# A change to a kernel

A Trainium2 kernel in Tile. Each change is traced through the code before it is run; then its result is given, and at the end why.

## The inputs

From the reference program:

~~~python
D_MODEL = 2048
BATCH = 1
SEQ = 1024
DEPTH = 1
D_MIX = D_MODEL
SB_HEADS = 8
SB_HEAD_DIM = 128
SB_WIDTH = SB_HEADS * SB_HEAD_DIM
DF_HEADS = 8
DF_QK_DIM = 64
DF_V_DIM = 2 * DF_QK_DIM
DF_WIDTH = DF_HEADS * DF_V_DIM
ROPE_DIM = DF_QK_DIM // 4
ROPE_THETA = 500000.0
PLE_DIM = 256
Q_BLOCK = 128
NORM_EPS = 1e-6
SUBLN_EPS = 1e-5
LAMBDA_STD = 0.1
IN_SIZES = (SB_WIDTH, SB_WIDTH, SB_WIDTH, SB_WIDTH,
            DF_HEADS * 2 * DF_QK_DIM, DF_HEADS * 2 * DF_QK_DIM,
            DF_WIDTH, DF_WIDTH)
IN_COLS = sum(IN_SIZES)
kernel_name = "hybrid_stickbreak_diffattn_ple"
_drawn_inputs = setup_inputs
def setup_inputs(seed: int = 0) -> dict:
    key = jax.random.key(seed)
    ks = jax.random.split(key, 16)
    f32 = jnp.float32
    nrm = lambda k, shape, scale: jax.random.normal(k, shape, f32) * scale
    return {
        "x": nrm(ks[0], (BATCH, SEQ, D_MODEL), 1.0),
        "p": nrm(ks[1], (DEPTH, BATCH, SEQ, PLE_DIM), 1.0),
        "norm_mix_g": 1.0 + nrm(ks[2], (DEPTH, D_MODEL), 0.02),
        "w_in": nrm(ks[3], (DEPTH, D_MODEL, IN_COLS), D_MODEL ** -0.5),
        "lambda_q1": nrm(ks[4], (DEPTH, DF_QK_DIM), LAMBDA_STD),
        "lambda_k1": nrm(ks[5], (DEPTH, DF_QK_DIM), LAMBDA_STD),
        "lambda_q2": nrm(ks[6], (DEPTH, DF_QK_DIM), LAMBDA_STD),
        "lambda_k2": nrm(ks[7], (DEPTH, DF_QK_DIM), LAMBDA_STD),
        "subln_g": 1.0 + nrm(ks[8], (DEPTH, DF_V_DIM), 0.02),
        "w_out": nrm(ks[9], (DEPTH, D_MIX, D_MODEL), D_MIX ** -0.5),
        "norm_ple_g": 1.0 + nrm(ks[10], (DEPTH, D_MODEL), 0.02),
        "w_ple_gate": nrm(ks[11], (DEPTH, D_MODEL, D_MODEL), D_MODEL ** -0.5),
        "w_ple_proj": nrm(ks[12], (DEPTH, PLE_DIM, D_MODEL), PLE_DIM ** -0.5),
        "norm_final_g": 1.0 + nrm(ks[13], (D_MODEL,), 0.02),
    }
def setup_inputs(seed=0):
    import zlib
    import numpy as np
    out = dict(_drawn_inputs(seed))
    spreads = {}
    factors = {'norm_mix_g': 3.93,
     'lambda_k1': 6.312,
     'lambda_q2': 6.707,
     'subln_g': 69.371,
     'norm_ple_g': 200.0,
     'norm_final_g': 21.283,
     'p': 3.172,
     'w_ple_gate': 4.517,
     'w_ple_proj': 3.175}
    for name, (base, spread) in spreads.items():
        noise = np.random.default_rng([zlib.crc32(name.encode()), seed]).standard_normal(out[name].shape)
        drawn = base * np.exp(spread * noise) if base else spread * noise
        out[name] = __import__('jax').numpy.asarray(drawn.astype(out[name].dtype))
    for name, factor in factors.items():
        out[name] = (out[name] * factor).astype(out[name].dtype)
    return out
~~~

## The kernel

This version passes the check below. Lines that stand in the diff are not repeated here, as marked.

~~~python
import math
from contextlib import ExitStack
import numpy as np
import concourse.bass as bass
import concourse.tile as tile
from concourse import mybir
from concourse import bacc as _bacc
from concourse.bass_utils import run_bass_kernel_spmd
F32 = mybir.dt.float32
F32R = mybir.dt.float32r
BF16 = mybir.dt.bfloat16
AF = mybir.ActivationFunctionType
ALU = mybir.AluOpType
AX = mybir.AxisListType
P = 128
D = 2048
S = 1024
HALF = 512
NK = D // P
H = 8
SB_SCALE = 128.0 ** -0.5
DF_SCALE = 64.0 ** -0.5
EPS = 1e-6
SUB_EPS = 1e-5
LAM0 = 0.8 - 0.6 * math.exp(0.0)
NEG = -1.0e30
def build(nc, tc, ap):
    with ExitStack() as ctx:
        _body(ctx, nc, tc, ap)
def _body(ctx, nc, tc, ap):
# ... lines 31 to 364 stand in the diff
    a["gvec"] = c(np.stack([g.reshape(NK, P).T for g in (norm_mix_g[0], norm_ple_g[0], norm_final_g)], axis=1))
    a["subg"] = c(subln_g.reshape(P, 1))
    a["lamv"] = c(np.broadcast_to(np.stack([lambda_q1[0], lambda_k1[0], lambda_q2[0], lambda_k2[0]])[None], (P, 4, 64)))
    a["ident"] = np.eye(P, dtype=np.float32)
    bf = mybir.dt.np(BF16)
    a["identb"] = np.eye(P, dtype=np.float32).astype(bf)
    i = np.arange(P)
    m = np.zeros((P, 2, P), np.float32)
    m[:, 0, :] = np.where(i[None, :] > i[:, None], 0.0, NEG)
    m[:, 1, :] = np.where(i[None, :] >= i[:, None], 0.0, NEG)
    a["masks"] = m.astype(bf)
    pos = np.arange(S - 1, -1, -1, dtype=np.float32)
    inv = (np.float32(500000.0) ** (-np.arange(0, 16, 2, dtype=np.float32) / np.float32(16))).astype(np.float32)
    ang = (pos[:, None] * inv[None, :]).astype(np.float32)
    co, si = np.cos(ang).T, np.sin(ang).T
    rope = np.zeros((2, P, S), np.float32)
    rope[0] = 1.0
    for b in (0, 64):
        rope[0, b:b + 8] = co
# ... lines 384 to 390 stand in the diff
    nc = _bacc.Bacc("TRN2", target_bir_lowering=False, num_devices=1)
    aps = {k: nc.dram_tensor(k, v.shape, mybir.dt.from_np(v.dtype), kind="ExternalInput").ap() for k, v in arrays.items()}
    aps["out"] = nc.dram_tensor("out_0_dram", (D, S), F32, kind="ExternalOutput").ap()
    with tile.TileContext(nc) as tc:
        build(nc, tc, aps)
    if not nc.is_finalized():
        nc.finalize()
    r = run_bass_kernel_spmd(nc, [arrays], core_ids=[0])
    o = np.asarray(r.results[0]["out_0_dram"]).reshape(D, S)
    return np.ascontiguousarray(o[:, ::-1].T)[None]
~~~

## The check

Each version is built for the chip and then run in the instruction-level simulator with its race detector on. The run must end, and the outputs must be finite and agree with the reference within bounds. A version can fail by a data race, a semaphore race, a deadlock, NaN or inf, wrong values, a read of memory that it has not written, or a refusal by the build. The simulator fills memory that was never written with NaN and refuses most reads of bytes that still belong to an earlier tile. Tile gives a tile its slot at its first write; tiles of one tag take their slots in the order in which the code first writes them, while other ready work may be reordered; a deadlock over slots is found when the kernel is built.

## Change 1, to the kernel above

~~~diff
--- before.py
+++ after.py
@@ -31,334 +31,397 @@
     PSUM = bass.MemoryType.PSUM
     const = ctx.enter_context(tc.tile_pool(name="const", bufs=1))
     xp = ctx.enter_context(tc.tile_pool(name="xp", bufs=1))
-    wp = ctx.enter_context(tc.tile_pool(name="wp", bufs=3))
-    ev = ctx.enter_context(tc.tile_pool(name="ev", bufs=2))
-    pp = ctx.enter_context(tc.tile_pool(name="pp", bufs=2, space=PSUM))
+    wp = ctx.enter_context(tc.tile_pool(name="wp", bufs=2))
+    ev = ctx.enter_context(tc.tile_pool(name="ev", bufs=1))
+    pp = ctx.enter_context(tc.tile_pool(name="pp", bufs=1, space=PSUM))
     dram = ctx.enter_context(tc.tile_pool(name="dram", bufs=1, space=bass.MemoryType.DRAM))
+    V, G, A, T = nc.vector, nc.gpsimd, nc.scalar, nc.tensor
     def cload(name, shape, dt=F32):
         t = const.tile(shape, dt, name=name, tag=name)
         nc.sync.dma_start(t, ap[name])
         return t
+    def f32t(name, n=HALF):
+        return ev.tile([P, n], F32, name=name, tag="f32", bufs=4)
     gvec = cload("gvec", [P, 3, NK])
     subg_raw = cload("subg", [P, 1])
     ident = cload("ident", [P, P])
     identb = cload("identb", [P, P], BF16)
     masks = cload("masks", [P, 2, P], BF16)
-    onesd = const.tile([P, P], F32, name="onesd", tag="onesd")
-    nc.gpsimd.memset(onesd, 1.0 / D)
-    onesh = const.tile([P, P], F32, name="onesh", tag="onesh")
-    nc.gpsimd.memset(onesh, 1.0 / P)
+    ones = const.tile([P, P], F32, name="ones", tag="ones")
+    G.memset(ones, 1.0 / P)
     eps6 = const.tile([P, 1], F32, name="eps6", tag="eps6")
-    nc.gpsimd.memset(eps6, EPS)
+    G.memset(eps6, EPS)
     eps5 = const.tile([P, 1], F32, name="eps5", tag="eps5")
-    nc.gpsimd.memset(eps5, SUB_EPS)
+    G.memset(eps5, SUB_EPS)
     subg = const.tile([P, 1], F32, name="subg2", tag="subg2")
-    nc.vector.tensor_scalar(subg, subg_raw, 1.0 - LAM0, None, op0=ALU.mult)
-    lamv = cload("lamv", [P, 4, 64])
-    lprod = const.tile([P, 2, 64], F32, name="lprod", tag="lprod")
-    nc.vector.tensor_tensor(lprod, lamv[:, 0::2, :], lamv[:, 1::2, :], op=ALU.mult)
+    V.tensor_scalar(subg, subg_raw, 1.0 - LAM0, None, op0=ALU.mult)
+    lamv = f32t("lamv").rearrange("p (a b) -> p a b", a=8)[:, 0:4, :]
+    nc.sync.dma_start(lamv, ap["lamv"])
+    lprod = f32t("lprod").rearrange("p (a b) -> p a b", a=8)[:, 0:2, :]
+    V.tensor_tensor(lprod, lamv[:, 0::2, :], lamv[:, 1::2, :], op=ALU.mult)
     lsum = const.tile([P, 2], F32, name="lsum", tag="lsum")
-    nc.vector.reduce_sum(lsum, lprod, axis=AX.X)
-    nc.scalar.activation(lsum, lsum, AF.Exp)
+    V.reduce_sum(lsum, lprod, axis=AX.X)
+    A.activation(lsum, lsum, AF.Exp)
     lam = const.tile([P, 1], F32, name="lam", tag="lam")
-    nc.vector.tensor_tensor(lam, lsum[:, 0:1], lsum[:, 1:2], op=ALU.subtract)
-    nc.vector.tensor_scalar(lam, lam, LAM0, None, op0=ALU.add)
-    def rstd_from(ms, eps_t, eps, out, n):
-        nc.scalar.activation(out, ms, AF.Ln, bias=eps_t[:, 0:1])
-        nc.scalar.activation(out, out, AF.Exp, scale=-0.5)
-        t = ev.tile([P, n], F32, name="nt", tag="f32")
-        nc.gpsimd.tensor_tensor(t, out, out, op=ALU.mult)
-        nc.vector.scalar_tensor_tensor(t, ms, eps, t, op0=ALU.add, op1=ALU.mult)
-        nc.vector.tensor_scalar(t, t, -0.5, 1.5, op0=ALU.mult, op1=ALU.add)
-        nc.gpsimd.tensor_tensor(out, out, t, op=ALU.mult)
+    V.tensor_tensor(lam, lsum[:, 0:1], lsum[:, 1:2], op=ALU.subtract)
+    V.tensor_scalar(lam, lam, LAM0, None, op0=ALU.add)
+    def rstd_from(ms, scale, eps_t, eps, out, n):
+        A.activation(out, ms, AF.Ln, bias=eps_t[:, 0:1], scale=scale)
+        A.activation(out, out, AF.Exp, scale=-0.5)
+        t = f32t("nt", n)
+        G.tensor_tensor(t, out, out, op=ALU.mult)
+        V.scalar_tensor_tensor(t, ms, eps / scale, t, op0=ALU.add, op1=ALU.mult)
+        V.tensor_scalar(t, t, -0.5 * scale, 1.5, op0=ALU.mult, op1=ALU.add)
+        G.tensor_tensor(out, out, t, op=ALU.mult)
     class SumSq:
-        def __init__(self, n):
-            self.acc = ev.tile([P, HALF], F32, name=f"ssq{n}", tag="ssq", bufs=1)
+        def __init__(self):
+            self.acc = ev.tile([P, HALF], F32, name="ssq", tag="ssq")
             self.first = True
         def add(self, t):
             if self.first:
-                nc.scalar.activation(self.acc, t, AF.Square)
+                A.activation(self.acc, t, AF.Square)
                 self.first = False
             else:
-                s = ev.tile([P, HALF], F32, name="sq", tag="f32")
-                nc.scalar.activation(s, t, AF.Square)
-                nc.gpsimd.tensor_tensor(self.acc, self.acc, s, op=ALU.add)
+                s = f32t("sq")
+                A.activation(s, t, AF.Square)
+                G.tensor_tensor(self.acc, self.acc, s, op=ALU.add)
         def rstd(self, tag):
-            ps = pp.tile([P, HALF], F32, name="ssps", tag="t")
-            nc.tensor.matmul(ps, onesd, self.acc, start=True, stop=True)
-            out = ev.tile([P, HALF], F32, name="rstd", tag=tag, bufs=1)
-            rstd_from(ps, eps6, EPS, out, HALF)
+            ps = pp.tile([P, HALF], F32, name="ssps", tag="tp")
+            T.matmul(ps, ones, self.acc, start=True, stop=True)
+            out = f32t("rstd2") if tag is None else ev.tile([P, HALF], F32, name="rstd", tag=tag)
+            rstd_from(ps, 1.0 / NK, eps6, EPS, out, HALF)
             return out
-    def split_scaled(kt, src, gcol):
-        h = xp.tile([P, HALF], F32R, name=f"xh{kt}", tag=f"xh{kt}")
-        l = xp.tile([P, HALF], F32R, name=f"xl{kt}", tag=f"xl{kt}")
-        if gcol is None:
-            nc.scalar.copy(h, src)
-            nc.vector.tensor_tensor(l, src, h.bitcast(F32), op=ALU.subtract)
-        else:
-            nc.scalar.activation(h, src, AF.Copy, scale=gcol)
-            nc.vector.scalar_tensor_tensor(l, src, gcol, h.bitcast(F32), op0=ALU.mult, op1=ALU.subtract)
+    PROD = ((0, 0), (2, 2), (5, 5), (4, 4), (3, 3), (6, 1), (1, 6))
+    def x_forms(pool, j, raw, g1=None, g2=None):
+        f0 = raw.rearrange("p a (b n) -> p (a b) n", b=2)
+        if g1 is not None:
+            V.tensor_scalar(raw[:, 0, :], raw[:, 0, :], g1, None, op0=ALU.mult)
+            V.tensor_scalar(raw[:, 1, :], raw[:, 1, :], g2, None, op0=ALU.mult)
+        f1 = pool.tile([P, 4, 256], F32, name="f1", tag="bt", bufs=4 if pool.name == "at" else 3)
+        G.tensor_tensor(f1[:, 0, :], f0[:, 0, :], f0[:, 2, :], op=ALU.add)
+        G.tensor_tensor(f1[:, 1, :], f0[:, 0, :], f0[:, 1, :], op=ALU.subtract)
+        V.tensor_tensor(f1[:, 2, :], f1[:, 0, :], f0[:, 1, :], op=ALU.subtract)
+        V.tensor_tensor(f1[:, 3, :], f0[:, 3, :], f1[:, 2, :], op=ALU.subtract)
+        h = xp.tile([P, 7, 256], F32R, name=f"xh{j}", tag=f"xh{j}")
+        l = xp.tile([P, 7, 256], F32R, name=f"xl{j}", tag=f"xl{j}")
+        A.copy(h[:, 0:3, :], f0[:, 1:4, :])
+        V.tensor_tensor(l[:, 0:3, :], f0[:, 1:4, :], h[:, 0:3, :].bitcast(F32), op=ALU.subtract)
+        A.copy(h[:, 3:7, :], f1)
+        V.tensor_tensor(l[:, 3:7, :], f1, h[:, 3:7, :].bitcast(F32), op=ALU.subtract)
         return h, l
-    def unit(wsrc, X):
-        acc = [pp.tile([P, HALF], F32, name=f"acc{c}", tag="acc") for c in range(2)]
-        for pc in range(4):
-            raw = wp.tile([P, 2, 2, 2, P], F32, name="wraw", tag="wraw")
-            nc.sync.dma_start(raw, wsrc[pc])
-            hi = wp.tile([P, 2, 2, 2, P], F32R, name="whi", tag="whi")
-            lo = wp.tile([P, 2, 2, 2, P], F32R, name="wlo", tag="wlo")
-            nc.scalar.copy(hi, raw)
-            nc.vector.tensor_tensor(lo, raw, hi.bitcast(F32), op=ALU.subtract)
-            for k2 in range(2):
-                for kh in range(2):
-                    xh, xl = X[pc * 2 + k2 + 8 * kh]
-                    first = pc == 0 and k2 == 0 and kh == 0
-                    last = pc == 3 and k2 == 1 and kh == 1
-                    for c in range(2):
-                        nc.tensor.matmul(acc[c], hi[:, k2, kh, c, :], xh, start=first, stop=False)
-                        nc.tensor.matmul(acc[c], hi[:, k2, kh, c, :], xl, start=False, stop=False)
-                        nc.tensor.matmul(acc[c], lo[:, k2, kh, c, :], xh, start=False, stop=last)
-        return acc
+    def unit(wsrc, X, emit, filler=None, a0b=1):
+        acc = [pp.tile([P, 2, 256], F32, name=f"acc{i}", tag=f"acc{i}", bufs=a0b if i == 0 else 1) for i in range(4)]
+        for j in range(8):
+            w = wp.tile([P, 8, P], F32, name="w", tag="w", bufs=3)
+            nc.sync.dma_start(w[:, 0:4, :], wsrc[j])
+            G.tensor_tensor(w[:, 4:6, :], w[:, 0, None, :].broadcast_to([P, 2, P]), w[:, 1:3, :], op=ALU.subtract)
+            G.tensor_tensor(w[:, 6, :], w[:, 1, :], w[:, 5, :], op=ALU.subtract)
+            G.tensor_tensor(w[:, 7, :], w[:, 6, :], w[:, 3, :], op=ALU.subtract)
+            wh = wp.tile([P, 7, P], F32R, name="wh", tag="wh")
+            wl = wp.tile([P, 7, P], F32R, name="wl", tag="wl")
+            A.copy(wh, w[:, 1:8, :])
+            V.tensor_tensor(wl, w[:, 1:8, :], wh.bitcast(F32), op=ALU.subtract)
+            xh, xl = X[j]
+            for n, (xi, wi) in enumerate(PROD):
+                o = acc[n // 2][:, n % 2, :]
+                st = j == 0 and n % 2 == 0
+                sp = j == 7
+                T.matmul(o, wh[:, wi, :], xh[:, xi, :], start=st, stop=False, skip_group_check=True)
+                T.matmul(o, wh[:, wi, :], xl[:, xi, :], start=False, stop=False, skip_group_check=True)
+                T.matmul(o, wl[:, wi, :], xh[:, xi, :], start=False, stop=sp, skip_group_check=True)
+            if filler is not None:
+                filler()
+        p1, p2 = acc[0][:, 0, :], acc[0][:, 1, :]
+        p6, p7 = acc[1][:, 0, :], acc[1][:, 1, :]
+        p5, p3 = acc[2][:, 0, :], acc[2][:, 1, :]
+        p4 = acc[3][:, 0, :]
+        f0 = f32t("f0")
+        f1 = f32t("f1")
+        u2 = ev.tile([P, 256], F32, name="u2", tag="u2")
+        u3 = ev.tile([P, 256], F32, name="u3", tag="u3")
+        with tc.high_priority():
+            A.copy(u2, p1)
+            V.tensor_tensor(f0[:, 256:], u2, p2, op=ALU.add)
+            V.tensor_tensor(u2, u2, p6, op=ALU.add)
+            V.tensor_tensor(u3, u2, p7, op=ALU.add)
+            V.tensor_tensor(u2, u2, p5, op=ALU.add)
+            V.tensor_tensor(f1[:, 256:], u2, p3, op=ALU.add)
+            V.tensor_tensor(f1[:, 0:256], u3, p5, op=ALU.add)
+            V.tensor_tensor(f0[:, 0:256], u3, p4, op=ALU.subtract)
+        emit(f0, f1)
     mixed_d = dram.tile([2, NK, P, HALF], F32, name="mixed_d", tag="mixed_d")
     k_d = dram.tile([2 * H, 2, P, HALF], F32R, name="k_d", tag="k_d")
     v_d = dram.tile([2 * H, 2, P, HALF], F32R, name="v_d", tag="v_d")
-    with tc.tile_pool(name="at", bufs=2) as at:
+    def attention(at, half, hd, qh, ql, K, VV, sg, steps):
+        sb = hd < H
+        nkey = HALF * len(K)
+        nb = nkey // P
+        def scores(r0, rb):
+            z = pp.tile([P, S], F32, name="z", tag="z")
+            rs = slice(rb * P, rb * P + P)
+            for ki, (kh_, kl_) in enumerate(K):
+                c0 = min(rb * P, HALF - 256) if ki == 0 else 0
+                o = z[:, ki * HALF + c0:(ki + 1) * HALF]
+                T.matmul(o, qh[r0, rs], kh_[r0, c0:], start=True, stop=False)
+                T.matmul(o, qh[r0, rs], kl_[r0, c0:], start=False, stop=False)
+                T.matmul(o, ql[r0, rs], kh_[r0, c0:], start=False, stop=(ki == 1))
+                if ki == 0:
+                    T.matmul(z[:, rs], identb, masks[:, 0 if sb else 1, :], start=False, stop=True)
+            return z
+        for pr in range(2):
+            ws = []
+            for rb in (2 * pr, 2 * pr + 1):
+                off = rb * P
+                vw = slice(off, nkey)
+                if sb:
+                    z = scores(slice(0, P), rb)
+                    pt = at.tile([P, S], F32, name="pt", tag="bt", bufs=4)
+                    bt = at.tile([P, S], F32, name="bt", tag="bt", bufs=4)
+                    st = at.tile([P, S], F32, name="st", tag="bt", bufs=4)
+                    A.activation(pt[:, vw], z[:, vw], AF.Sigmoid, scale=-SB_SCALE)
+                    A.activation(bt[:, vw], z[:, vw], AF.Sigmoid, scale=SB_SCALE)
+                    G.memset(st[:, off:off + 1], 1.0)
+                    V.tensor_tensor_scan(st[:, off + 1:nkey], pt[:, off:nkey - 1], pt[:, off:nkey - 1], initial=1.0, op0=ALU.mult, op1=ALU.bypass)
+                    G.tensor_tensor(bt[:, vw], st[:, vw], bt[:, vw], op=ALU.mult)
+                    ws.append(bt)
+                else:
+                    e = []
+                    r = []
+                    for c in range(2):
+                        z = scores(slice(64 * c, 64 * c + 64), rb)
+                        mx = at.tile([P, 1], F32, name="mx", tag="mx", bufs=8)
+                        V.reduce_max(mx, z[:, vw], axis=AX.X)
+                        V.tensor_scalar(mx, mx, -DF_SCALE, None, op0=ALU.mult)
+                        et = at.tile([P, S], F32, name="et", tag="bt", bufs=4)
+                        l = at.tile([P, 1], F32, name="l", tag="l", bufs=8)
+                        A.activation(et[:, vw], z[:, vw], AF.Exp, bias=mx[:, 0:1], scale=DF_SCALE, accum_out=l)
+                        V.reciprocal(l, l)
+                        e.append(et)
+                        r.append(l)
+                    V.tensor_tensor(r[1], r[1], lam, op=ALU.mult)
+                    G.tensor_scalar(e[1][:, vw], e[1][:, vw], r[1][:, 0:1], 0.0, op0=ALU.mult, op1=ALU.add)
+                    V.scalar_tensor_tensor(e[0][:, vw], e[0][:, vw], r[0][:, 0:1], e[1][:, vw], op0=ALU.mult, op1=ALU.subtract)
+                    ws.append(e[0])
+                yield
+            av = pp.tile([P, 2 * P], F32, name="av", tag="av")
+            for g0 in range(2 * pr, nb, 2):
+                tp = pp.tile([P, 2, 2, P], F32, name="tp", tag="tp")
+                wh = at.tile([P, 2, 2, P], F32R, name="awh", tag="awh", bufs=2)
+                wl = at.tile([P, 2, 2, P], F32R, name="awl", tag="awl", bufs=2)
+                for j in range(2):
+                    for b in range(2):
+                        if g0 + j < 2 * pr + b:
+                            continue
+                        T.transpose(tp[:, j, b, :], ws[b][:, (g0 + j) * P:(g0 + j + 1) * P], ident)
+                if g0 == 2 * pr:
+                    parts = [(slice(0, 1), slice(0, 1)), (slice(1, 2), slice(0, 2))]
+                    V.memset(wh[:, 0, 1, :].bitcast(F32), 0.0)
+                    V.memset(wl[:, 0, 1, :].bitcast(F32), 0.0)
+                else:
+                    parts = [(slice(0, 2), slice(0, 2))]
+                for a, b in parts:
+                    A.copy(wh[:, a, b, :], tp[:, a, b, :])
+                    V.tensor_tensor(wl[:, a, b, :], tp[:, a, b, :], wh[:, a, b, :].bitcast(F32), op=ALU.subtract)
+                for j in range(2):
+                    blk = g0 + j
+                    vh_, vl_ = VV[blk // 4]
+                    first = blk == 2 * pr
+                    last = blk == nb - 1
+                    whj = wh[:, j, :, :].rearrange("p a b -> p (a b)")
+                    wlj = wl[:, j, :, :].rearrange("p a b -> p (a b)")
+                    T.matmul(av, vh_[:, blk % 4, :], whj, start=first, stop=False)
+                    T.matmul(av, vl_[:, blk % 4, :], whj, start=False, stop=False)
+                    T.matmul(av, vh_[:, blk % 4, :], wlj, start=False, stop=last)
+                yield
+            ms_ = slice(pr * 2 * P, (pr + 1) * 2 * P)
+            if sb:
+                V.tensor_tensor(sg[:, ms_], av, sg[:, ms_], op=ALU.mult)
+            else:
+                sq = f32t("sqv", 2 * P)
+                A.activation(sq, av, AF.Square)
+                V.scalar_tensor_tensor(sg[:, ms_], av, subg[:, 0:1], sg[:, ms_], op0=ALU.mult, op1=ALU.mult)
+                msq = pp.tile([P, 2 * P], F32, name="msq", tag="tp")
+                T.matmul(msq, ones, sq, start=True, stop=True)
+                rs_ = f32t("rsub", 2 * P)
+                rstd_from(msq, 1.0, eps5, SUB_EPS, rs_, 2 * P)
+                G.tensor_tensor(sg[:, ms_], sg[:, ms_], rs_, op=ALU.mult)
+            yield
+        nc.sync.dma_start(mixed_d[half, hd], sg)
+    class Filler:
+        def __init__(self):
+            self.g = None
+            self.n = 1
+        def set(self, g, n):
+            self.flush()
+            self.g, self.n = g, n
+        def __call__(self):
+            if self.g is not None:
+                for _ in range(self.n):
+                    if next(self.g, 1):
+                        self.g = None
+                        return
+        def flush(self):
+            if self.g is not None:
+                for _ in self.g:
+                    pass
+                self.g = None
+    fill = Filler()
+    with tc.tile_pool(name="at", bufs=1) as at:
         for half in (1, 0):
             tsl = slice(half * HALF, half * HALF + HALF)
             X = []
-            ss = SumSq(half)
-            for i in range(NK):
-                kt = (i // 2) + 8 * (i % 2)
-                xt = ev.tile([P, HALF], F32, name="xt", tag="xt")
-                nc.sync.dma_start(xt, ap["xT"][kt * P:(kt + 1) * P, tsl])
-                X.append((kt, split_scaled(kt, xt, gvec[:, 0, kt:kt + 1])))
-                ss.add(xt)
-            X = dict(X)
+            ss = SumSq()
+            for j in range(8):
+                raw = at.tile([P, 2, HALF], F32, name="raw", tag="bt", bufs=4)
+                for i in range(2):
+                    kt = j + 8 * i
+                    nc.sync.dma_start(raw[:, i, :], ap["xT"][kt * P:(kt + 1) * P, tsl])
+                    ss.add(raw[:, i, :])
+                X.append(x_forms(at, j, raw, gvec[:, 0, j:j + 1], gvec[:, 0, j + 8:j + 9]))
             rstd = ss.rstd("rstd")
-            cosT = at.tile([P, HALF], F32, name="cosT", tag="cosT", bufs=1)
-            sinT = at.tile([P, HALF], F32, name="sinT", tag="sinT", bufs=1)
-            nc.sync.dma_start(cosT, ap["rope"][0, :, tsl])
-            nc.sync.dma_start(sinT, ap["rope"][1, :, tsl])
             for hd in range(2 * H):
                 sb = hd < H
                 wsrc = ap["w_in"][hd]
-                acc = unit(wsrc[0], X)
-                qk = []
-                for c, nm in ((0, "q"), (1, "k")):
-                    f = ev.tile([P, HALF], F32, name=nm + "f", tag="f32")
-                    nc.vector.tensor_tensor(f, acc[c], rstd, op=ALU.mult)
-                    if not sb:
-                        sw = ev.tile([P, HALF], F32, name="sw", tag="sw", bufs=1)
-                        nc.vector.stream_shuffle(sw, f, [i + 8 if i < 8 else i - 8 if i < 16 else i for i in range(32)])
-                        nc.gpsimd.tensor_tensor(sw, sw, sinT, op=ALU.mult)
-                        nc.gpsimd.tensor_tensor(f, f, cosT, op=ALU.mult)
-                        nc.gpsimd.tensor_tensor(f, f, sw, op=ALU.add)
-                    hi = at.tile([P, HALF], F32R, name=nm + "h", tag=nm + "h")
-                    lo = at.tile([P, HALF], F32R, name=nm + "l", tag=nm + "l")
-                    nc.scalar.copy(hi, f)
-                    nc.vector.tensor_tensor(lo, f, hi.bitcast(F32), op=ALU.subtract)
-                    qk.append((hi, lo))
-                (qh, ql), ko = qk
-                acc = unit(wsrc[1], X)
-                vf = ev.tile([P, HALF], F32, name="vf", tag="f32")
-                nc.vector.tensor_tensor(vf, acc[0], rstd, op=ALU.mult)
-                sg = at.tile([P, HALF], F32, name="sg", tag="sg")
-                gf = ev.tile([P, HALF], F32, name="gf", tag="f32")
-                nc.vector.tensor_tensor(gf, acc[1], rstd, op=ALU.mult)
-                if sb:
-                    nc.scalar.activation(sg, gf, AF.Sigmoid)
-                else:
-                    nc.scalar.activation(sg, gf, AF.Exp, scale=-1.0)
-                    nc.scalar.activation(sg, sg, AF.Ln, bias=1.0)
-                    nc.scalar.activation(sg, sg, AF.Exp, scale=-1.0)
-                nc.gpsimd.tensor_tensor(sg, sg, gf, op=ALU.mult)
-                vps = pp.tile([P, 4, P], F32, name="vps", tag="t")
-                for j in range(4):
-                    nc.tensor.transpose(vps[:, j, :], vf[:, j * P:(j + 1) * P], ident)
-                vh = at.tile([P, 4, P], F32R, name="vh", tag="vh")
-                vl = at.tile([P, 4, P], F32R, name="vl", tag="vl")
-                nc.scalar.copy(vh, vps)
-                nc.vector.tensor_tensor(vl, vps, vh.bitcast(F32), op=ALU.subtract)
+                st = {}
+                if hd == H:
+                    cs = at.tile([P, 2, HALF], F32, name="cs", tag="bt", bufs=4)
+                    nc.sync.dma_start(cs, ap["rope"][:, :, tsl])
+                def emit_vg(f0, f1):
+                    V.tensor_tensor(f0, f0, rstd, op=ALU.mult)
+                    V.tensor_tensor(f1, f1, rstd, op=ALU.mult)
+                    sg = at.tile([P, HALF], F32, name="sg", tag="sg", bufs=2)
+                    if sb:
+                        A.activation(sg, f1, AF.Sigmoid)
+                    else:
+                        A.activation(sg, f1, AF.Exp, scale=-1.0)
+                        A.activation(sg, sg, AF.Ln, bias=1.0)
+                        A.activation(sg, sg, AF.Exp, scale=-1.0)
+                    G.tensor_tensor(sg, sg, f1, op=ALU.mult)
+                    vps = pp.tile([P, 4, P], F32, name="vps", tag="tp")
+                    for j in range(4):
+                        T.transpose(vps[:, j, :], f0[:, j * P:(j + 1) * P], ident)
+                    vh = at.tile([P, 4, P], F32R, name="vh", tag="vh", bufs=2)
+                    vl = at.tile([P, 4, P], F32R, name="vl", tag="vl", bufs=2)
+                    A.copy(vh, vps)
+                    V.tensor_tensor(vl, vps, vh.bitcast(F32), op=ALU.subtract)
+                    st["sg"], st["v"] = sg, (vh, vl)
+                def emit_qk(f0, f1):
+                    out = []
+                    for f, nm in ((f0, "q"), (f1, "k")):
+                        V.tensor_tensor(f, f, rstd, op=ALU.mult)
+                        if not sb:
+                            sw = f32t("sw")
+                            V.stream_shuffle(sw, f, [i + 8 if i < 8 else i - 8 if i < 16 else i for i in range(32)])
+                            G.tensor_tensor(sw, sw, cs[:, 1, :], op=ALU.mult)
+                            G.tensor_tensor(f, f, cs[:, 0, :], op=ALU.mult)
+                            G.tensor_tensor(f, f, sw, op=ALU.add)
+                        hi = at.tile([P, HALF], F32R, name=nm + "h", tag=nm + "h")
+                        lo = at.tile([P, HALF], F32R, name=nm + "l", tag=nm + "l")
+                        A.copy(hi, f)
+                        V.tensor_tensor(lo, f, hi.bitcast(F32), op=ALU.subtract)
+                        out.append((hi, lo))
+                    st["q"], st["k"] = out
+                unit(wsrc[1], X, emit_vg, fill)
+                unit(wsrc[0], X, emit_qk, fill)
+                fill.flush()
+                (qh, ql), ko = st["q"], st["k"]
+                vh, vl = st["v"]
                 if half == 1:
-                    nc.gpsimd.dma_start(k_d[hd, 0], ko[0])
-                    nc.gpsimd.dma_start(k_d[hd, 1], ko[1])
-                    nc.gpsimd.dma_start(v_d[hd, 0], vh.rearrange("p a b -> p (a b)"))
-                    nc.gpsimd.dma_start(v_d[hd, 1], vl.rearrange("p a b -> p (a b)"))
+                    for j in range(2):
+                        G.dma_start(k_d[hd, j], ko[j])
+                        G.dma_start(v_d[hd, j], st["v"][j].rearrange("p a b -> p (a b)"))
                     K = [ko]
-                    V = [(vh, vl)]
+                    VV = [st["v"]]
                 else:
                     k2 = []
                     v2 = []
                     for j in range(2):
                         t = at.tile([P, HALF], F32R, name=f"k2{j}", tag=f"k2{j}")
-                        nc.gpsimd.dma_start(t, k_d[hd, j])
+                        G.dma_start(t, k_d[hd, j])
                         k2.append(t)
                         t = at.tile([P, 4, P], F32R, name=f"v2{j}", tag=f"v2{j}")
-                        nc.gpsimd.dma_start(t.rearrange("p a b -> p (a b)"), v_d[hd, j])
+                        G.dma_start(t.rearrange("p a b -> p (a b)"), v_d[hd, j])
                         v2.append(t)
                     K = [ko, k2]
-                    V = [(vh, vl), v2]
-                nkey = HALF * len(K)
-                mix = at.tile([P, HALF], F32, name="mix", tag="mix")
-                def scores(r0, rb):
-                    z = pp.tile([P, S], F32, name="z", tag="z")
-                    rs = slice(rb * P, rb * P + P)
-                    for ki, (kh_, kl_) in enumerate(K):
-                        c0 = min(rb * P, HALF - 256) if ki == 0 else 0
-                        o = z[:, ki * HALF + c0:(ki + 1) * HALF]
-                        nc.tensor.matmul(o, qh[r0, rs], kh_[r0, c0:], start=True, stop=False)
-                        nc.tensor.matmul(o, qh[r0, rs], kl_[r0, c0:], start=False, stop=False)
-                        nc.tensor.matmul(o, ql[r0, rs], kh_[r0, c0:], start=False, stop=(ki == 1))
-                        if ki == 0:
-                            nc.tensor.matmul(z[:, rs], identb, masks[:, 0 if sb else 1, :], start=False, stop=True)
-                    return z
-                for pr in range(2):
-                    ws = []
-                    for rb in (2 * pr, 2 * pr + 1):
-                        off = rb * P
-                        vw = slice(off, nkey)
-                        if sb:
-                            z = scores(slice(0, P), rb)
-                            pt = at.tile([P, S], F32, name="pt", tag="pt")
-                            bt = at.tile([P, S], F32, name="bt", tag="bt", bufs=3)
-                            st = at.tile([P, S], F32, name="st", tag="st", bufs=1)
-                            nc.scalar.activation(pt[:, vw], z[:, vw], AF.Sigmoid, scale=-SB_SCALE)
-                            nc.scalar.activation(bt[:, vw], z[:, vw], AF.Sigmoid, scale=SB_SCALE)
-                            nc.gpsimd.memset(st[:, off:off + 1], 1.0)
-                            nc.vector.tensor_tensor_scan(st[:, off + 1:nkey], pt[:, off:nkey - 1], pt[:, off:nkey - 1], initial=1.0, op0=ALU.mult, op1=ALU.bypass)
-                            nc.gpsimd.tensor_tensor(bt[:, vw], st[:, vw], bt[:, vw], op=ALU.mult)
-                            ws.append(bt)
-                        else:
-                            e = []
-                            r = []
-                            for c in range(2):
-                                z = scores(slice(64 * c, 64 * c + 64), rb)
-                                mx = at.tile([P, 1], F32, name="mx", tag="mx", bufs=8)
-                                nc.vector.reduce_max(mx, z[:, vw], axis=AX.X)
-                                nc.vector.tensor_scalar(mx, mx, -DF_SCALE, None, op0=ALU.mult)
-                                et = at.tile([P, S], F32, name="et", tag="pt" if c else "bt", bufs=2 if c else 3)
-                                l = at.tile([P, 1], F32, name="l", tag="l", bufs=8)
-                                nc.scalar.activation(et[:, vw], z[:, vw], AF.Exp, bias=mx[:, 0:1], scale=DF_SCALE, accum_out=l)
-                                nc.vector.reciprocal(l, l)
-                                e.append(et)
-                                r.append(l)
-                            nc.vector.tensor_tensor(r[1], r[1], lam, op=ALU.mult)
-                            nc.gpsimd.tensor_scalar(e[1][:, vw], e[1][:, vw], r[1][:, 0:1], 0.0, op0=ALU.mult, op1=ALU.add)
-                            nc.vector.scalar_tensor_tensor(e[0][:, vw], e[0][:, vw], r[0][:, 0:1], e[1][:, vw], op0=ALU.mult, op1=ALU.subtract)
-                            ws.append(e[0])
-                    av = pp.tile([P, 2 * P], F32, name="av", tag="t")
-                    nb = nkey // P
-                    for g0 in range(2 * pr, nb, 2):
-                        tp = pp.tile([P, 2, 2, P], F32, name="tp", tag="t")
-                        wh = at.tile([P, 2, 2, P], F32R, name="wh", tag="wh")
-                        wl = at.tile([P, 2, 2, P], F32R, name="wl", tag="wl")
-                        for j in range(2):
-                            for b in range(2):
-                                if g0 + j < 2 * pr + b:
-                                    continue
-                                nc.tensor.transpose(tp[:, j, b, :], ws[b][:, (g0 + j) * P:(g0 + j + 1) * P], ident)
-                        if g0 == 2 * pr:
-                            parts = [(slice(0, 1), slice(0, 1)), (slice(1, 2), slice(0, 2))]
-                            nc.vector.memset(wh[:, 0, 1, :].bitcast(F32), 0.0)
-                            nc.vector.memset(wl[:, 0, 1, :].bitcast(F32), 0.0)
-                        else:
-                            parts = [(slice(0, 2), slice(0, 2))]
-                        for a, b in parts:
-                            nc.scalar.copy(wh[:, a, b, :], tp[:, a, b, :])
-                            nc.vector.tensor_tensor(wl[:, a, b, :], tp[:, a, b, :], wh[:, a, b, :].bitcast(F32), op=ALU.subtract)
-                        for j in range(2):
-                            blk = g0 + j
-                            vh_, vl_ = V[blk // 4]
-                            first = blk == 2 * pr
-                            last = blk == nb - 1
-                            whj = wh[:, j, :, :].rearrange("p a b -> p (a b)")
-                            wlj = wl[:, j, :, :].rearrange("p a b -> p (a b)")
-                            nc.tensor.matmul(av, vh_[:, blk % 4, :], whj, start=first, stop=False)
-                            nc.tensor.matmul(av, vl_[:, blk % 4, :], whj, start=False, stop=False)
-                            nc.tensor.matmul(av, vh_[:, blk % 4, :], wlj, start=False, stop=last)
-                    ms_ = slice(pr * 2 * P, (pr + 1) * 2 * P)
-                    if sb:
-                        nc.vector.tensor_tensor(mix[:, ms_], av, sg[:, ms_], op=ALU.mult)
-                    else:
-                        sq = ev.tile([P, 2 * P], F32, name="sqv", tag="f32")
-                        nc.scalar.activation(sq, av, AF.Square)
-                        nc.vector.scalar_tensor_tensor(mix[:, ms_], av, subg[:, 0:1], sg[:, ms_], op0=ALU.mult, op1=ALU.mult)
-                        msq = pp.tile([P, 2 * P], F32, name="msq", tag="t")
-                        nc.tensor.matmul(msq, onesh, sq, start=True, stop=True)
-                        rs_ = ev.tile([P, 2 * P], F32, name="rsub", tag="rsub")
-                        rstd_from(msq, eps5, SUB_EPS, rs_, 2 * P)
-                        nc.gpsimd.tensor_tensor(mix[:, ms_], mix[:, ms_], rs_, op=ALU.mult)
-                nc.gpsimd.dma_start(mixed_d[half, hd], mix)
+                    VV = [st["v"], v2]
+                fill.set(attention(at, half, hd, qh, ql, K, VV, st["sg"], None), 1)
+        fill.flush()
     with tc.tile_pool(name="cp", bufs=1) as cp:
         for half in (1, 0):
             tsl = slice(half * HALF, half * HALF + HALF)
-            X = {}
-            for i in range(NK):
-                kt = (i // 2) + 8 * (i % 2)
-                mt = ev.tile([P, HALF], F32, name="mt", tag="xt")
-                nc.sync.dma_start(mt, mixed_d[half, kt])
-                X[kt] = split_scaled(kt, mt, None)
+            X = []
+            for j in range(8):
+                raw = cp.tile([P, 2, HALF], F32, name="rawm", tag="bt", bufs=3)
+                for i in range(2):
+                    nc.sync.dma_start(raw[:, i, :], mixed_d[half, j + 8 * i])
+                X.append(x_forms(cp, j, raw))
             h = {}
-            ss = SumSq(2 + half)
+            ss = SumSq()
             pt = []
             for k in range(2):
-                praw = ev.tile([P, HALF], F32, name="praw", tag="xt")
+                praw = f32t("praw")
                 nc.sync.dma_start(praw, ap["pT"][k * P:(k + 1) * P, tsl])
                 ph = cp.tile([P, HALF], F32R, name=f"ph{k}", tag=f"ph{k}")
                 pl = cp.tile([P, HALF], F32R, name=f"pl{k}", tag=f"pl{k}")
-                nc.scalar.copy(ph, praw)
-                nc.vector.tensor_tensor(pl, praw, ph.bitcast(F32), op=ALU.subtract)
+                A.copy(ph, praw)
+                V.tensor_tensor(pl, praw, ph.bitcast(F32), op=ALU.subtract)
                 pt.append((ph, pl))
             for u in range(8):
-                acc = unit(ap["w_out"][u], X)
-                for c in range(2):
-                    ch = u + 8 * c
-                    xt = ev.tile([P, HALF], F32, name="xres", tag="xt")
-                    nc.gpsimd.dma_start(xt, ap["xT"][ch * P:(ch + 1) * P, tsl])
-                    h[ch] = cp.tile([P, HALF], F32, name=f"h{ch}", tag=f"h{ch}")
-                    nc.vector.tensor_tensor(h[ch], acc[c], xt, op=ALU.add)
-                    ss.add(h[ch])
+                def emit_h(*f):
+                    for c in range(2):
+                        ch = u + 8 * c
+                        h[ch] = cp.tile([P, HALF], F32, name=f"h{ch}", tag=f"h{ch}")
+                        nc.sync.dma_start(h[ch], ap["xT"][ch * P:(ch + 1) * P, tsl])
+                        G.tensor_tensor(h[ch], h[ch], f[c], op=ALU.add)
+                        ss.add(h[ch])
+                unit(ap["w_out"][u], X, emit_h)
             rstd = ss.rstd("rstd")
-            X = {}
-            for i in range(NK):
-                kt = (i // 2) + 8 * (i % 2)
-                X[kt] = split_scaled(kt, h[kt], gvec[:, 1, kt:kt + 1])
-            ss = SumSq(4 + half)
+            X = []
+            for j in range(8):
+                raw = cp.tile([P, 2, HALF], F32, name="rawh", tag="bt", bufs=3)
+                for i in range(2):
+                    A.activation(raw[:, i, :], h[j + 8 * i], AF.Copy, scale=gvec[:, 1, j + 8 * i:j + 8 * i + 1])
+                X.append(x_forms(cp, j, raw))
+            ss = SumSq()
             for u in range(8):
-                wr = wp.tile([P, 2, 2, P], F32, name="pw", tag="wraw")
-                nc.gpsimd.dma_start(wr, ap["w_pp"][u])
-                wh = wp.tile([P, 2, 2, P], F32R, name="pwh", tag="whi")
-                wl = wp.tile([P, 2, 2, P], F32R, name="pwl", tag="wlo")
-                nc.scalar.copy(wh, wr)
-                nc.vector.tensor_tensor(wl, wr, wh.bitcast(F32), op=ALU.subtract)
+                wr = wp.tile([P, 2, 2, P], F32, name="pw", tag="w", bufs=3)
+                nc.sync.dma_start(wr, ap["w_pp"][u])
+                wh = wp.tile([P, 2, 2, P], F32R, name="pwh", tag="wh")
+                wl = wp.tile([P, 2, 2, P], F32R, name="pwl", tag="wl")
+                A.copy(wh, wr)
+                V.tensor_tensor(wl, wr, wh.bitcast(F32), op=ALU.subtract)
                 ple = pp.tile([P, 2, HALF], F32, name="ple", tag="z")
                 for c in range(2):
                     for k in range(2):
-                        nc.tensor.matmul(ple[:, c, :], wh[:, k, c, :], pt[k][0], start=k == 0, stop=False)
-                        nc.tensor.matmul(ple[:, c, :], wh[:, k, c, :], pt[k][1], start=False, stop=False)
-                        nc.tensor.matmul(ple[:, c, :], wl[:, k, c, :], pt[k][0], start=False, stop=k == 1)
-                acc = unit(ap["w_gate"][u], X)
-                for c in range(2):
-                    ch = u + 8 * c
-                    gt = ev.tile([P, HALF], F32, name="gt", tag="f32")
-                    nc.vector.tensor_tensor(gt, acc[c], rstd, op=ALU.mult)
-                    nc.scalar.activation(gt, gt, AF.Sigmoid)
-                    nc.vector.tensor_tensor(gt, gt, ple[:, c, :], op=ALU.mult)
-                    nc.gpsimd.tensor_tensor(h[ch], h[ch], gt, op=ALU.add)
-                    ss.add(h[ch])
-            rstd2 = ss.rstd("rstd2")
+                        T.matmul(ple[:, c, :], wh[:, k, c, :], pt[k][0], start=k == 0, stop=False)
+                        T.matmul(ple[:, c, :], wh[:, k, c, :], pt[k][1], start=False, stop=False)
+                        T.matmul(ple[:, c, :], wl[:, k, c, :], pt[k][0], start=False, stop=k == 1)
+                def emit_g(*f):
+                    for c in range(2):
+                        ch = u + 8 * c
+                        gt = f[c]
+                        V.tensor_tensor(gt, gt, rstd, op=ALU.mult)
+                        A.activation(gt, gt, AF.Sigmoid)
+                        V.tensor_tensor(gt, gt, ple[:, c, :], op=ALU.mult)
+                        G.tensor_tensor(h[ch], h[ch], gt, op=ALU.add)
+                        ss.add(h[ch])
+                unit(ap["w_gate"][u], X, emit_g)
+            rstd2 = ss.rstd(None)
             for ch in range(NK):
-                ot = ev.tile([P, HALF], F32, name="ot", tag="xt")
-                nc.vector.scalar_tensor_tensor(ot, h[ch], gvec[:, 2, ch:ch + 1], rstd2, op0=ALU.mult, op1=ALU.mult)
-                nc.gpsimd.dma_start(ap["out"][ch * P:(ch + 1) * P, tsl], ot)
+                ot = f32t("ot")
+                V.scalar_tensor_tensor(ot, h[ch], gvec[:, 2, ch:ch + 1], rstd2, op0=ALU.mult, op1=ALU.mult)
+                nc.sync.dma_start(ap["out"][ch * P:(ch + 1) * P, tsl], ot)
 def _layout(x, p, norm_mix_g, w_in, lambda_q1, lambda_k1, lambda_q2, lambda_k2, subln_g,
             w_out, norm_ple_g, w_ple_gate, w_ple_proj, norm_final_g):
     c = np.ascontiguousarray
+    def blocks(w):
+        return c(np.stack([w[..., 0, 1, :], w[..., 0, 0, :], w[..., 1, 1, :], w[..., 1, 0, :]], axis=-2))
     def wsq(w):
-        return c(w[0].reshape(2, 4, 2, P, 2, 8, P).transpose(5, 1, 3, 2, 0, 4, 6))
+        return blocks(w[0].reshape(2, 8, P, 2, 8, P).transpose(4, 1, 2, 0, 3, 5))
     a = {}
     a["xT"] = c(x[0].T[:, ::-1])
     a["pT"] = c(p[0, 0].T[:, ::-1])
-    a["w_in"] = c(w_in[0].reshape(2, 4, 2, P, 2, 2, 2, 8, P).transpose(4, 7, 5, 1, 3, 2, 0, 6, 8).reshape(16, 2, 4, P, 2, 2, 2, P))
+    a["w_in"] = blocks(w_in[0].reshape(2, 8, P, 2, 2, 2, 8, P).transpose(3, 6, 4, 1, 2, 0, 5, 7).reshape(16, 2, 8, P, 2, 2, P))
     a["w_out"] = wsq(w_out)
     a["w_gate"] = wsq(w_ple_gate)
     a["w_pp"] = c(w_ple_proj[0].reshape(2, P, 2, 8, P).transpose(3, 1, 0, 2, 4))
@@ -384,7 +447,7 @@
         rope[0, b + 8:b + 16] = co
         rope[1, b:b + 8] = -si
         rope[1, b + 8:b + 16] = si
-    a["rope"] = rope
+    a["rope"] = c(rope.transpose(1, 0, 2))
     return a
 def kernel(**inputs):
     arrays = _layout(**{k: np.asarray(v) for k, v in inputs.items()})
~~~

### Trace

1. The diff, hunk by hunk.
- Pools: `wp` bufs 3→2, `ev` 2→1, `pp` 2→1. New helper `f32t` uses tag "f32" with bufs=4. `lamv` and `lprod` move into "f32".
- `onesd` and `onesh` merge into `ones` (1/P). `rstd_from` gains `scale`. `SumSq.rstd` uses PSUM tag "tp".
- `split_scaled` becomes `x_forms`: xh/xl tiles [P,7,256], plus `f1` in tag "bt".
- `unit` becomes a seven-product scheme on PSUM tags acc0..acc3, with a `filler` call per j and an `emit` callback.
- Attention becomes a generator with tags "z", "av", "tp". `pt`, `bt`, `st` and `et` all move to tag "bt" with bufs=4 in pool `at`. Output goes into `sg`.
- Main loop: `raw` in "bt". `cosT`/`sinT` become `cs` in "bt", loaded at `hd == H`. Attention of head hd is interleaved into the units of head hd+1.
- `cp` stage: `raw` in "bt" with bufs=3, `h` loaded by DMA, `rstd2` and `ot` in "f32".
- Layout: `blocks`, new weight order, `rope` transposed to (P,2,S).

2. PSUM count. acc0..acc3 are [P,2,256] fp32, 2 KiB each, 4 banks. "z" is [P,1024], 2 banks. "av" takes 1 bank and "tp" takes 1 bank. The total is 8 of 8, so it fits. In each acc bank `st = j == 0 and n % 2 == 0` starts only the first group. The Trainium skill, page "PSUM — Partial Sum Buffer", states this idiom: the first matmul in the bank clears the bits, and a later group on disjoint columns finds them clear and overwrites. Halves 0 and 1 are disjoint columns, so n=1 is correct.

3. Does the new norm scale match? `ones` gives sum/128, and `scale` 1/NK gives sum/2048. The Newton term is `(ms + eps/scale) * r²` times `-0.5*scale`, which equals -0.5·(scale·ms+eps)·r². Closed.

4. SBUF per partition, in KiB.
- xp: 16 × 7 = 112.
- wp: w 3×4, wh 2×3.5, wl 2×3.5 = 26.
- ev: f32 8, ssq 2, rstd 2, u2/u3 2 = 14.
- const: about 2.2.
- at: bt 16, awh/awl 8, sg 4, vh/vl 8, q/k 8, k2/v2 8, mx/l 0.5 = 52.5.

In bytes: 114688 + 26624 + 14336 + about 2200 + 53760 = about 211,600. The Trainium skill, page "SBUF — State Buffer", gives about 208 KiB usable, which is about 212,800. The margin is about 1.2 KB. With `cp` in place of `at`: bt 12, ph/pl 8, h 32 = 52 KiB, slightly less. The sum fits on these figures, with the padding of the small const tiles estimated.

5. Tag "bt" in the x stage. Per j, `raw` and `f1` are live, 2 of 4 slots. Both are last read inside `x_forms`. At half 0 the pending attention of head 15 has not yet been traced past creation, so it holds no slot. No blocking here.

6. Tag "bt" for sb heads (hd 0..7), no `cs` yet.
- rb=0 writes `pt`, `bt`, `st`: 3 slots. `pt` dies at the scan and `st` at the multiply. `bt` stays in `ws`.
- rb=1 needs 3 more with 1 held: 4 of 4.
- The transposes then free both.

Without `cs`, these heads fit exactly.

7. Where does `cs` enter? At `hd == H`, `cs = at.tile(..., tag="bt", bufs=4)` is written by DMA. Its readers are `cs[:, 1, :]` and `cs[:, 0, :]` in `emit_qk` for hd = 8..15, so it holds a slot until head 15. At that point in the trace `fill.set(attention(... hd=7 ...))` has only created the generator. Head 7 is an sb head, and its tiles are first written after `cs`, through `filler()` in `unit(wsrc[1], X, emit_vg, fill)`. Same-tag tiles are first written in code order, so `cs` takes its slot before them. Three slots remain for head 7.

8. Head 7, pr=0, rb=0. `pt`, `bt` and `st` fill slots 2, 3 and 4. The scan reads `pt` and frees it. `G.tensor_tensor(bt, st, bt)` frees `st`. Held: `cs` and `bt`(rb0). This trip completes.

9. Head 7, pr=0, rb=1. Two slots are free.
- `A.activation(pt[:, vw], ...)` takes one and `A.activation(bt[:, vw], ...)` takes the other.
- `G.memset(st[:, off:off + 1], 1.0)` is next in the tag's order and needs a fifth slot.

Can any of the four be released?
- `pt`(rb1) is last read by `V.tensor_tensor_scan(st[...], pt[...])`, which writes `st` and so needs `st`'s slot.
- `bt`(rb1) is rewritten by `G.tensor_tensor(bt, st, bt)`, which reads `st`.
- `bt`(rb0) is read by `T.transpose(tp[:, j, b, :], ws[b]...)` over all g0.
- `cs` is read up to head 15.

10. Could the b=0 transposes run early and free `bt`(rb0)? Half 1 has nb=4, so g0 = 0, 2. The g0=0 `tp` could take the single "tp" slot and receive (0,0) and (1,0). It also needs (1,1) from `ws[1]`, and `A.copy(wh[:, a, b, :], tp[:, a, b, :])` over `slice(0, 2)` of b reads it. The g0=2 `tp` cannot get the slot until the g0=0 tile is released, and it reads blocks 2 and 3 of `ws[0]`. So `bt`(rb0) waits on `ws[1]`, which waits on `st`. That way out is shut.

11. Could `cs` be released first? Its last reader is `emit_qk` of head 15. `qh` has one buffer, so `qh` of head 9 waits for head 8's scores. The "z" tile and head 8's `et` tiles come after `st` of head 7 in their tags' order. Head 15 therefore cannot be reached before `st` is written. The cycle is closed: `st` needs a slot, and all four holders depend on `st`. It follows from the slot counts and holds on every schedule.

12. Remaining places.
- DF heads with `cs` held: e0(rb0), e0(rb1), e1(rb1) plus `cs` is 4, which fits.
- "f32" in `emit_qk`: f0, f1, `sw` and filler tiles `sqv`, `rsub`, `nt` traced earlier and self-releasing.
- `rstd2` held with `ot` rotating through 3 slots works.
- GpSimd operands `f[c]`, `w` and `cs` are in SBUF. The DVE combine lines each read one PSUM input.
- Products: with f0 = (A11, A12, A21, A22) and w = (B12, B11, B22, B21), `PROD[0]` pairs xh[0]=f0[1] with wh[0]=w[1]. `p1` feeds `f0[:, 256:]` with `p2` = f0[3]·w[3], the second token half of column block 0. That is consistent. The remaining products do not affect the order of failure.

13. Weighing. The slot cycle in tag "bt" (`cs`, `bt` rb0, `pt` rb1, `bt` rb1, with `st` waiting) is certain on every schedule. It arises at head 7 of half 1, and the build finds a deadlock over slots before any run. The rival is an SBUF refusal given the margin of about 1.2 KB of step 4, which the sum does not show. The forecast is a deadlock found at build.

Verdict before the run: it deadlocks (chance of passing: 4 in 100).

### Result

The version deadlocked.

~~~text
DeadlockException: Deadlock detected!
Tile v20_12860 (needed by I-12861, InstDMACopy from kernel.py::343) is waiting for a slot of tag 'v20' (without tag= or offset=, a tile's tag is its name) of pool 'at' (bufs=1); all of that tag's slots are held by v20_12136.
Tile v21_12864 (needed by I-12865, InstDMACopy from kernel.py::343) is waiting for a slot of tag 'v21' (without tag= or offset=, a tile's tag is its name) of pool 'at' (bufs=1); all of that tag's slots are held by v21_12140.
Tile k20_12858 (needed by I-12859, InstDMACopy from kernel.py::340) is waiting for a slot of tag 'k20' (without tag= or offset=, a tile's tag is its name) of pool 'at' (bufs=1); all of that tag's slots are held by k20_12134.
Tile k21_12862 (needed by I-12863, InstDMACopy from kernel.py::340) is waiting for a slot of tag 'k21' (without tag= or offset=, a tile's tag is its name) of pool 'at' (bufs=1); all of that tag's slots are held by k21_12138.
Tile st_5453 (needed by I-5456, InstMemset from kernel.py::183) is waiting for a slot of tag 'bt' of pool 'at' (bufs=4); all of that tag's slots are held by bt_5409, bt_5452, cs_5367, pt_5451.
Tile tp_5538 (needed by I-5541, InstMatmult from kernel.py::215) is waiting for a slot of tag 'tp' (without tag= or offset=, a tile's tag is its name) of pool 'pp' (bufs=1); all of that tag's slots are held by tp_5490.
Tile z_5657 (needed by I-5658, InstMatmult from kernel.py::165) is waiting for a slot of tag 'z' (without tag= or offset=, a tile's tag is its name) of pool 'pp' (bufs=1); all of that tag's slots are held by z_5614.
Tile qh_6011 (needed by I-6013, InstTensorCopy from kernel.py::320) is waiting for a slot of tag 'qh' (without tag= or offset=, a tile's tag is its name) of pool 'at' (bufs=1); all of that tag's slots are held by qh_5354.
[cut]
~~~

## Trying a fix

Steps 7 and 9 found this fault: `st_5453` needs a fifth "bt" slot while `cs_5367`, `bt_5409`, `pt_5451` and `bt_5452` hold all four. A repair must delay the first write of `cs` until head 7 is traced; its creation may stay. The message is cut.

~~~diff
--- before.py
+++ after.py
@@ -286,5 +286,4 @@
                 if hd == H:
                     cs = at.tile([P, 2, HALF], F32, name="cs", tag="bt", bufs=4)
-                    nc.sync.dma_start(cs, ap["rope"][:, :, tsl])
                 def emit_vg(f0, f1):
                     V.tensor_tensor(f0, f0, rstd, op=ALU.mult)
@@ -308,4 +307,6 @@
                 def emit_qk(f0, f1):
                     out = []
+                    if hd == H:
+                        nc.sync.dma_start(cs, ap["rope"][:, :, tsl])
                     for f, nm in ((f0, "q"), (f1, "k")):
                         V.tensor_tensor(f, f, rstd, op=ALU.mult)
~~~

Sixteen filler calls precede `emit_qk` of head 8; head 7 needs 10 in half 1 and 14 in half 0, so its "bt" tiles are all traced before `cs` is written. Later heads peak at three `et` tiles plus `cs`, exactly four. The patch adds no space. The seven products recombine correctly on recount. What remains at risk is anything the deadlock hid. Chance of passing: 85 in 100.

The patched version passed the check.

The patched version passed, with no run on a chip, so moving the DMA cures the slot cycle. It gives up the load of `cs` ahead of head 8's units. No `fill.flush()` guards it: it rests on sixteen filler calls covering head 7's fourteen. "A repair must delay the first write" is too strong: with `bt`'s activation after the scan, head 7 would peak at three tiles beside `cs`.

## Why change 1 failed

The deciding rule is the slot count in the code: at head 7, pr=0, rb=1, five tiles of tag "bt" are live and the tag has four slots. A slot comes free only after its tile's last use.

In the kernel before the change `st`, `cosT` and `sinT` each had their own tag, and `pt` shared tag "pt" only with the second `et`. None of them took a slot of "bt".

On a chip. The build stops while the instructions are being ordered, so no program exists and nothing reaches a chip.

The trace in hindsight. The forecast of a deadlock at build was right, and steps 7 and 9 decided it.

Step 10 is borne out by tp_5538 waiting on tp_5490. The `qh` wait that step 11 names is real, but the chain likely blocks one head earlier: qh_5354 precedes cs_5367, so it is likely head 7's, and qh_6011 head 8's. The step also places the "z" tile after `st` in tag order; `st` is in tag "bt", and the "z" tiles queue in their own tag, as z_5657 does behind z_5614. The conclusion of the step stands. Step 4 rested on estimated padding of the const tiles. No space refusal came, and the patched version, which passed, keeps the same tiles and slots.

To carry over. When a change merges tags or interleaves one loop trip's work into the next, count the tiles of each tag that must be live together, from the first write of a long-lived tile to its last use, including the deferred work of the previous trip, and compare the peak with `bufs`. A tile that waits for a slot which comes free without it is no deadlock.
